# A change to a kernel

A Trainium2 kernel in Tile. Each change is traced through the code before it is run; then its result is given, and at the end why.

## The inputs

From the reference program:

~~~python
D_MODEL = 1024
BATCH = 1
SEQ = 1024
DEPTH = 2
N_MIXERS = 2
N_RET = (DEPTH + 1) // 2
N_S5 = DEPTH // 2
RET_HEADS = 4
RET_DK = D_MODEL // RET_HEADS
RET_DV = 2 * RET_DK
RET_QK = RET_HEADS * RET_DK
RET_V = RET_HEADS * RET_DV
RET_PROJ = 2 * RET_QK + 2 * RET_V
RET_CHUNK = 128
ROPE_BASE = 10000.0
S5_GROUP = 16
S5_GROUPS = D_MODEL // S5_GROUP
S5_STATE = 64
DT_MIN = 1e-3
DT_MAX = 1e-1
D_FF = 2816
CONV_W = 3
EPS = 1e-6
kernel_name = "hybrid_retention_s5_convffn_adaln"
~~~

The reference program's inputs, by name, type and shape:

~~~text
x: float32 [1, 1024, 1024]
c: float32 [1, 1024]
pos: int32 [1, 1024]
ada_w: float32 [2, 1024, 6144]
ada_b: float32 [2, 6144]
ret_w_in: float32 [1, 1024, 6144]
ret_w_out: float32 [1, 2048, 1024]
s5_w_in: float32 [1, 1024, 1024]
s5_lam_re: float32 [1, 64, 64]
s5_lam_im: float32 [1, 64, 64]
s5_log_dt: float32 [1, 64]
s5_b_re: float32 [1, 64, 64, 16]
s5_b_im: float32 [1, 64, 64, 16]
s5_c_re: float32 [1, 64, 16, 64]
s5_c_im: float32 [1, 64, 16, 64]
s5_d: float32 [1, 1024]
s5_w_glu: float32 [1, 1024, 2048]
ffn_w_up: float32 [2, 1024, 5632]
ffn_conv_w: float32 [2, 3, 1, 2816]
ffn_conv_b: float32 [2, 2816]
ffn_w_down: float32 [2, 2816, 1024]
final_norm_g: float32 [1024]
~~~

## The kernel

This version passes the check below. Parts that the changes do not touch are left out, as marked.

~~~python
import math
from contextlib import ExitStack
import numpy as np
import concourse.bass as bass
import concourse.tile as tile
from concourse import mybir
from concourse._compat import with_exitstack
F32 = mybir.dt.float32
F32R = mybir.dt.float32r
I32 = mybir.dt.int32
AF = mybir.ActivationFunctionType
ALU = mybir.AluOpType
PSUM = bass.MemoryType.PSUM
P = 128
T = 1024
D = 1024
KT = D // P
HW = 512
HEADS = 4
DK = 256
DV = 512
CH = 128
NCH = T // CH
MID = 4
FF = 2816
NFF = FF // P
G = 64
SS = 64
GI = 16
EPS = 1e-6
# ... lines 31 to 34 left out
MAGIC = 12582912.0
PI_LO = 3.1415925
HALF_PI = float(np.float32(math.pi / 2.0))
GELU_C = math.sqrt(2.0 / math.pi)
C_ID = 0
C_MASK = C_ID + P
C_KS = C_MASK + HEADS * P
C_EPS = C_KS + HEADS
C_FREQ = C_EPS + HEADS
C_SGN = C_FREQ + 1
C_NSGN = C_SGN + 1
C_IDX = C_NSGN + 1
C_EYE = C_IDX + P
C_HPI = C_EYE + GI
C_END = C_HPI + 1
def log_gamma():
    return np.log1p(-np.exp2(-5.0 - np.arange(HEADS, dtype=np.float64))).astype(np.float32).astype(np.float64)
# ... lines 52 to 69 left out
def trunk_kernel(ctx: ExitStack, tc: tile.TileContext, x, c, pos, ada_w, ada_b, ret_w_in, ret_w_out,
# ... lines 71 to 74 left out
    NS = 33
    slots_p = ctx.enter_context(tc.tile_pool(name="slots", bufs=1))
    w_p = ctx.enter_context(tc.tile_pool(name="w", bufs=5))
    a_p = ctx.enter_context(tc.tile_pool(name="ada", bufs=1))
    t_p = ctx.enter_context(tc.tile_pool(name="tmp", bufs=1))
    k_p = ctx.enter_context(tc.tile_pool(name="const", bufs=1))
    s_p = ctx.enter_context(tc.tile_pool(name="small", bufs=3))
    ps_p = ctx.enter_context(tc.tile_pool(name="ps", bufs=1, space=PSUM))
    V = nc.vector
    A = nc.scalar
    PE = nc.tensor
    GP = nc.gpsimd
    SP = nc.sync
    free = list(range(NS))
    where = {}
    def take(dt=F32, name="s", newest=False):
        i = free.pop(-1 if newest else 0)
        t = slots_p.tile([P, T], dt, tag=f"s{i}", name=name)
        where[id(t)] = (i, t)
        return t
    def drop(*ts):
        for t in ts:
            free.append(where.pop(id(t))[0])
    def bank(i, name="bk"):
        return ps_p.tile([P, HW], F32, tag=f"b{i}", name=name)
    class Rot:
        def __init__(self, ids):
            self.ids, self.i = ids, 0
        def __call__(self, name="bk"):
            b = bank(self.ids[self.i % len(self.ids)], name)
            self.i += 1
            return b
    def gp_tt(out, in0, in1, op):
        GP.tensor_tensor(out=out, in0=in0, in1=in1, op=op)
    def gp_ts(out, in0, c_):
        GP.tensor_scalar(out=out, in0=in0, scalar1=c_, scalar2=1.0, op0=ALU.mult, op1=ALU.mult)
    def hsl(h):
        return slice(h * HW, (h + 1) * HW)
    def f(ap):
        return ap.bitcast(F32)
    def cols8(w, c0):
        return w[:, c0:c0 + P].rearrange("(k p) n -> p k n", p=P)
# ... lines 117 to 140 left out
    NB = NFF // 2
# ... lines 142 to 156 left out
    class Stream:
        RAW = 3
        BUFS = 5
        def __init__(self):
            self.items = list(weight_list())
            self.raw, self.hl = {}, {}
            self.nd = self.nsp = self.ng = self.use = 0
        def loads(self, upto=None):
            top = min(self.nsp + self.RAW, len(self.items))
            if upto is not None:
                top = min(top, upto)
            while self.nd < top:
                _, ap, k = self.items[self.nd]
                r = w_p.tile([P, T], F32, tag="wr", name="wr", bufs=self.RAW)
                SP.dma_start(out=r.rearrange("p (k n) -> p k n", k=k), in_=ap)
                self.raw[self.nd] = r
                self.nd += 1
        def split(self, later=None):
# ... lines 175 to 179 left out
            hi = w_p.tile([P, T], F32R, tag="whi", name="whi", bufs=self.BUFS)
            lo = w_p.tile([P, T], F32R, tag="wlo", name="wlo", bufs=self.BUFS)
# ... lines 182 to 185 left out
            self.nsp += 1
        def get(self, key, n=1, more=False):
            while self.nsp < self.ng + n:
                self.split()
            assert self.items[self.ng][0] == key, (self.items[self.ng][0], key)
            got = [self.hl.pop(self.ng + i) for i in range(n)]
            self.ng += n
            self.use = n + (self.use if more else 0)
            return got if n > 1 else got[0]
        def done(self, n=1):
            self.use -= n
        def pump(self):
            self.loads()
            if self.nsp < min(self.ng + self.BUFS - self.use, len(self.items)):
                self.split()
    W = Stream()
    bgq = []
    def bg(n=1):
        while n and bgq:
            try:
                next(bgq[0])
                n -= 1
            except StopIteration:
                bgq.pop(0)
    def tick(n=1):
        W.pump()
        bg(n)
    def bg_drain():
        while bgq:
            bg(1)
    cst = k_p.tile([P, C_END], F32, name="cst")
    A.dma_start(out=cst[:, 0:P], in_=const[:, 0:P])
    ident = cst[:, C_ID:C_ID + P]
    ones = k_p.tile([P, 1], F32, name="ones")
    V.memset(ones, 1.0)
    mhalf = k_p.tile([P, 4], F32, name="mhalf")
    V.memset(mhalf, -0.5)
    warm = k_p.tile([P, 1], F32, name="warm")
    A.activation(out=warm, in_=ones, func=AF.Silu)
    xnat = [take(F32, f"xnat{t}") for t in range(8)]
    def x_load(t):
        SP.dma_start(out=xnat[t], in_=x[0, t * P:(t + 1) * P, :])
    x_load(0)
    rows1 = t_p.tile([104, P], F32, tag="tB", name="rows1")
    A.dma_start(out=rows1[0:8], in_=c.rearrange("b (k p) -> (b k) p", p=P))
    A.dma_start(out=rows1[8:104], in_=ada_b.rearrange("l (m p) -> (l m) p", p=P))
    for t in range(1, 8):
        x_load(t)
    cond = k_p.tile([P, 8], F32, name="cond")
    adab = k_p.tile([P, 96], F32, name="adab")
    def cond_in(bk):
        PE.transpose(bk[:, 0:104], rows1, ident[0:104, 0:104])
        A.activation(out=cond, in_=bk[:, 0:8], func=AF.Silu)
        V.tensor_copy(adab, bk[:, 8:104])
    prm = k_p.tile([P, 2, 96], F32, name="prm")
    fing = prm[:, 0, 88:96]
    def convp(l, ff):
        return [prm[:, l, k * NFF + ff:k * NFF + ff + 1] for k in range(4)]
    mods = k_p.tile([P, 12, 8], F32, name="mods")
    def ada_slab(l, m, kt):
        return ada_w[l, kt * P:(kt + 1) * P, m * D:(m + 1) * D]
    def ada_acc(eng, acc, raw, kt, first):
        o = acc if first else raw
        if first or eng is GP:
            eng.tensor_scalar(out=o, in0=raw, scalar1=cond[:, kt:kt + 1], scalar2=1.0, op0=ALU.mult, op1=ALU.mult)
            if not first:
                eng.tensor_tensor(out=acc, in0=acc, in1=raw, op=ALU.add)
        else:
            eng.scalar_tensor_tensor(out=acc, in0=raw, scalar=cond[:, kt:kt + 1], in1=acc, op0=ALU.mult, op1=ALU.add)
    def ada_fin(acc, l, m, bk):
        i = l * 6 + m
        for k in range(8):
            PE.matmul(bk[:, k:k + 1], lhsT=acc[:, k * P:(k + 1) * P], rhs=ones, start=True, stop=True)
        V.tensor_tensor(out=mods[:, i, :], in0=bk[:, 0:8], in1=adab[:, i * 8:(i + 1) * 8], op=ALU.add)
        if m in (1, 4):
            V.tensor_scalar(out=mods[:, i, :], in0=mods[:, i, :], scalar1=1.0, scalar2=None, op0=ALU.add)
    def mod(l, m, kt):
        return mods[:, l * 6 + m, kt:kt + 1]
    def ada_bg(order, nb):
        seq = [(l, m, kt) for l, m in order for kt in range(8)]
        raws = {}
        def load(i):
            if i < len(seq):
                raws[i] = a_p.tile([P, D], F32, tag="ar", name="ar", bufs=2)
                SP.dma_start(out=raws[i], in_=ada_slab(*seq[i]))
# ... lines 271 to 273 left out
        for i, (l, m, kt) in enumerate(seq):
            load(i + 1)
            if kt == 0:
                acc = a_p.tile([P, D], F32, tag="aacc", name="aacc")
# ... lines 278 to 284 left out
    def plain(t, h):
        return t[:, hsl(h)]
    def chalf(t, h):
        return t.rearrange("p (t c) -> p t c", t=8)[:, :, h * 64:(h + 1) * 64]
    def chalf_n(t, h):
        return t.rearrange("p (t c) -> p c t", t=8)[:, h * 64:(h + 1) * 64, :]
    def as_sel(ap, sel):
        if sel is chalf:
            return ap.rearrange("p (t c) -> p t c", t=8)
        if sel is chalf_n:
            return ap.rearrange("p (c t) -> p c t", t=8)
        return ap
    class Norm:
        def __init__(self, sel):
            self.sel = sel
            self.acc = a_p.tile([P, 2, HW], F32, tag="aacc", name="nacc")
            self.sq = a_p.tile([P, 2, HW], F32, tag="ar", name="ar", bufs=2)
            self.n = 0
            self.xn = None
            self.run = None
        def add(self, h, m, xt, last=False):
            xv = self.sel(xt, h)
            acc = self.acc[:, h, :]
            if m == 0:
                A.activation(out=as_sel(acc, self.sel), in_=xv, func=AF.Square)
            else:
                sq = self.sq[:, self.n % 2, :]
                self.n += 1
                A.activation(out=as_sel(sq, self.sel), in_=xv, func=AF.Square)
                if last:
                    V.tensor_tensor(out=acc, in0=acc, in1=sq, op=ALU.add)
                else:
                    gp_tt(acc, acc, sq, ALU.add)
        def rstd(self, h, bk):
            for i in range(4):
                PE.matmul(bk[:, i:i + 1], lhsT=self.acc[:, h, i * P:(i + 1) * P], rhs=ones, start=True, stop=True)
            ve = s_p.tile([P, 4], F32, tag="ve", name="ve")
            V.tensor_scalar(out=ve, in0=bk[:, 0:4], scalar1=1.0 / D, scalar2=EPS, op0=ALU.mult, op1=ALU.add)
            rs = s_p.tile([P, 4], F32, tag="rs", name="rs")
            GP.tensor_tensor(out=rs, in0=ve, in1=mhalf, op=ALU.pow)
            return rs
        def steps(self, h, xs, l, ms, dst, bk_s, bk_r):
            rs = self.rstd(h, bank(bk_s))
            yield
            br = bank(bk_r)
            for i in range(4):
                PE.matmul(br[:, i * P:(i + 1) * P], lhsT=rs[:, i:i + 1].to_broadcast([P, P]), rhs=ident,
                          start=True, stop=True)
            rb = as_sel(br, self.sel)
            if self.xn is None:
                t0 = a_p.tile([P, 2, HW], F32, tag="ar", name="ar", bufs=2)
                self.extra = take(F32, "nx")
                self.xn = [t0[:, 0, :], t0[:, 1, :], self.extra[:, 0:HW], self.extra[:, HW:T]]
            yield
            for k in range(9):
                if k < 8:
                    if len(dst) <= k:
                        dst.extend(new_h(1))
                    xn = as_sel(self.xn[k % 4], self.sel)
                    V.tensor_tensor(out=xn, in0=self.sel(xs[k], h), in1=rb, op=ALU.mult)
                    if k % 2:
                        A.activation(out=self.sel(dst[k][0], h), in_=xn, func=AF.Identity, scale=mod(l, ms + 1, k), bias=mod(l, ms, k))
                    A.activation(out=xn, in_=xn, func=AF.Identity, scale=mod(l, ms + 1, k), bias=mod(l, ms, k))
                if k:
                    j = k - 1
                    xn = as_sel(self.xn[j % 4], self.sel)
                    hi, lo = self.sel(dst[j][0], h), self.sel(dst[j][1], h)
                    if j % 2 == 0:
                        V.tensor_copy(hi, xn)
                    if j < 7:
                        gp_tt(lo, xn, f(hi), ALU.subtract)
                    else:
                        V.tensor_tensor(out=lo, in0=xn, in1=f(hi), op=ALU.subtract)
                yield
            if h == 1:
                drop(self.extra)
        def start(self, *args):
            self.run = self.steps(*args)
        def step(self, n=1):
            while n and self.run is not None:
                n -= 1
                try:
                    next(self.run)
                except StopIteration:
                    self.run = None
        def flush(self):
            self.step(99)
        def mid(self, i):
            return lambda: self.step((0, 1, 2, 3)[i])
        def end(self, i):
            self.step((1, 2, 2, 9)[i])
    def modulate(sel, h, k, xn, hh, l, ms, dst):
        A.activation(out=hh, in_=xn, func=AF.Identity, scale=mod(l, ms + 1, k), bias=mod(l, ms, k))
        hi, lo = sel(dst[k][0], h), sel(dst[k][1], h)
        V.tensor_copy(hi, hh)
        if k % 2:
            gp_tt(lo, hh, f(hi), ALU.subtract)
        else:
            V.tensor_tensor(out=lo, in0=hh, in1=f(hi), op=ALU.subtract)
    def new_h(n=8):
        return [(take(F32R, "hh"), take(F32R, "hl")) for _ in range(n)]
    def mm3(bk, lh, ll, rh, rl, first, last):
        PE.matmul(bk, lhsT=lh, rhs=rh, start=first, stop=False)
        PE.matmul(bk, lhsT=lh, rhs=rl, start=False, stop=False)
        PE.matmul(bk, lhsT=ll, rhs=rh, start=False, stop=last)
    def gemm(bk, w, act, h, cols=slice(0, P), sel=plain, mid=None, ks=None, part=(True, True)):
        wh, wl = w
        ks = ks or range(len(act))
        o = as_sel(bk, sel)
        for k in ks:
            ah, al = sel(act[k][0], h), sel(act[k][1], h)
            mm3(o, wh[:, k, cols], wl[:, k, cols], ah, al, part[0] and k == ks[0], part[1] and k == ks[-1])
            if mid is not None and k == MID:
                mid()
    def wrap_angle(ang, k, E, p=None):
        E.tensor_scalar(out=k, in0=ang, scalar1=INV_2PI, scalar2=MAGIC, op0=ALU.mult, op1=ALU.add)
        E.tensor_scalar(out=k, in0=k, scalar1=-MAGIC, scalar2=1.0, op0=ALU.add, op1=ALU.mult)
        for c_ in (TWO_PI_1, TWO_PI_2, TWO_PI_3):
            if E is GP:
                E.tensor_scalar(out=p, in0=k, scalar1=-c_, scalar2=1.0, op0=ALU.mult, op1=ALU.mult)
                E.tensor_tensor(out=ang, in0=ang, in1=p, op=ALU.add)
            else:
                E.scalar_tensor_tensor(out=ang, in0=k, scalar=-c_, in1=ang, op0=ALU.mult, op1=ALU.add)
    def clamp_angle(ang):
        V.tensor_scalar(out=ang, in0=ang, scalar1=-PI_LO, scalar2=PI_LO, op0=ALU.max, op1=ALU.min)
    def reduce_angle(ang, k):
        wrap_angle(ang, k, V)
        clamp_angle(ang)
    hpi = cst[:, C_HPI:C_HPI + 1]
    def cos_sin(ang, k, cos, sin, sgn=1.0):
        A.activation(out=sin, in_=ang, func=AF.Sin, scale=sgn)
        V.scalar_tensor_tensor(out=k, in0=ang, scalar=-1.0, in1=ang, op0=ALU.mult, op1=ALU.max)
        A.activation(out=cos, in_=k, func=AF.Sin, scale=-1.0, bias=hpi)
    def g_out(bk, j, hf, sg):
        for i in range(2):
            A.activation(out=sg[hf * 2 + i].rearrange("p (v t) -> p v t", v=4)[:, j, :],
                         in_=bk[:, i * 256:(i + 1) * 256], func=AF.Silu)
    PBLK = 256
    ada_blk, blk_res = {}, {}
    def blk_load(b):
        ts = [take(F32, "blk") for _ in range(4)]
        for kt in range(8):
            SP.dma_start(out=ts[kt // 2][:, (kt % 2) * HW:(kt % 2 + 1) * HW].rearrange("p (m n) -> p m n", m=2),
                         in_=ada_w[0, kt * P:(kt + 1) * P, 0:2 * D].rearrange("p (m n) -> p m n", m=2)
                         [:, :, b * PBLK:(b + 1) * PBLK])
        ada_blk[b] = ts
    def blk_acc(b, between=None):
        ts = ada_blk.pop(b)
        if b % 2:
            acc = a_p.tile([P, 2, HW], F32, tag="ar", name="ar", bufs=2)
        else:
            acc = a_p.tile([P, 2, HW], F32, tag="aacc", name="bacc")
# ... lines 437 to 450 left out
    def blk_fin(b, bk):
        acc = blk_res.pop(b)
        for j in range(4):
            PE.matmul(bk[:, j:j + 1], lhsT=acc[:, j * P:(j + 1) * P], rhs=ones, start=True, stop=True)
        def adds():
            for m in (0, 1):
                V.tensor_tensor(out=mods[:, m, b * 2:b * 2 + 2], in0=bk[:, m * 2:m * 2 + 2],
                                in1=adab[:, m * 8 + b * 2:m * 8 + b * 2 + 2], op=ALU.add)
            V.tensor_scalar(out=mods[:, 1, b * 2:b * 2 + 2], in0=mods[:, 1, b * 2:b * 2 + 2], scalar1=1.0, scalar2=None, op0=ALU.add)
        return adds
# ... lines 461 to 464 left out
    ssq = k_p.tile([P, 8], F32, name="ssq")
    junk = t_p.tile([P, T], F32, tag="tA", name="junk")
# ... lines 467 to 469 left out
    for h in range(2):
        ve = s_p.tile([P, 4], F32, tag="ve", name="ve")
        rs = s_p.tile([P, 4], F32, tag="rs", name="rs")
        bks = [bank(k) for k in range(8)]
        for i in range(4):
# ... lines 475 to 479 left out
            else:
                st = s_p.tile([P, 2, 6], F32, tag="xst", name="xst")
                for j in range(2):
                    V.bn_stats(st[:, j, :], xnat[t][:, hsl(j)])
                mv = s_p.tile([P, 2], F32, tag="xmv", name="xmv")
# ... lines 485 to 487 left out
        V.tensor_scalar(out=ve, in0=ssq[:, h * 4:h * 4 + 4], scalar1=1.0 / D, scalar2=EPS, op0=ALU.mult, op1=ALU.add)
# ... lines 489 to 502 left out
    A.activation(out=rbs[:, HW:T], in_=br, func=AF.Copy)
# ... lines 504 to 506 left out
    hT = []
    xn8 = [[t_p.tile([P, 2, HW], F32, tag=tg, name="xn") for tg in tgs] for tgs in (("tC", "tD"), ("tA", "tB"))]
    def xn4(b, i):
        return xn8[b % 2][i // 2][:, i % 2, :]
    gb = [[bank(1 + j * 2 + h) for h in range(2)] for j in range(3)]
    pairs = [(k, h) for k in range(2) for h in range(2)]
    def blk_xn(b):
        for i, (k, h) in enumerate(pairs):
            eng = V if h else GP
            eng.tensor_tensor(out=xn4(b, i), in0=xT[2 * b + k][:, hsl(h)], in1=rbs[:, hsl(h)], op=ALU.mult)
# ... lines 517 to 530 left out
    def blk_mm(b, j):
        wh, wl = ws[j]
        for k in (2 * b, 2 * b + 1):
            for h in range(2):
                mm3(gb[j][h], wh[:, k, :], wl[:, k, :], hT[k][0][:, hsl(h)], hT[k][1][:, hsl(h)], k == 0, k == 7)
# ... lines 536 to 544 left out
    ws = [W.get(("g", 0, j), more=(j > 0)) for j in range(3)]
    SP.dma_start(out=cst[:, P:C_END], in_=const[:, P:C_END])
    SP.dma_start(out=posi, in_=pos.to_broadcast([P, T]))
    lam = t_p.tile([G, 4, SS], F32, tag="tE", name="lam")
    ldt = k_p.tile([G, 3], F32, name="ldt")
# ... lines 550 to 552 left out
    def blk_next(b):
        blk_xn(b)
        adds = blk_fin(b, bank(7 if b % 2 else 0))
        if b < 3:
            blk_acc(b + 1, {1: adds})
        else:
            adds()
        blk_mod(b)
    for b in range(4):
# ... lines 562 to 572 left out
        if b == 2:
            cosT, sinT = take(F32, "cos"), take(F32, "sin")
            kang = t_p.tile([P, T], F32, tag="tB", name="kang")
# ... lines 576 to 580 left out
        A.dma_start(out=x_d[k], in_=xT[k])
    drop(*xT, rbs, posi)
    def s5_decay():
        cos_sin(ang, kang, cosT, sinT)
        drop(ang)
        V.memset(ldt[:, 1:2], math.e)
        GP.tensor_tensor(out=ldt[:, 2:3], in0=ldt[:, 1:2], in1=ldt[:, 0:1], op=ALU.pow)
        gp_ts(lam[:, 2, :], lam[:, 0, :], ldt[:, 2:3])
        gp_ts(lam[:, 3, :], lam[:, 1, :], ldt[:, 2:3])
        yield
        for i in range(4):
            cs = slice(i * 16, (i + 1) * 16)
            GP.tensor_tensor(out=lam[:, 2, cs], in0=ldt[:, 1:2].to_broadcast([G, 16]), in1=lam[:, 2, cs], op=ALU.pow)
            yield
    def tables_in():
        rows2 = t_p.tile([96, P], F32, tag="tC", name="rows2")
# ... lines 597 to 599 left out
        rows3 = t_p.tile([88, P], F32, tag="tD", name="rows3")
# ... lines 601 to 610 left out
    GB = Rot([0, 1])
    B_S, B_KT, B_O, B_OT, B_ST = 4, 5, 6, 7, (2, 3)
    ada_rest = ada_bg([(0, 2), (0, 4), (0, 3), (0, 5), (1, 1), (1, 0), (1, 2), (1, 4), (1, 3), (1, 5)], GB)
    def g_unit(h, j, sg):
        w = W.get(("g", h, j))
        for hf in range(2):
            bk = GB()
            gemm(bk, w, hT, hf, mid=bg if h == 0 else None)
            g_out(bk, j, hf, sg)
            tick(2 if h == 0 else 1)
    def rot_unit(key, h, j, dst):
        w = W.get((key, h, j))
        for hf in range(2):
# ... lines 624 to 630 left out
            else:
                tmp = t_p.tile([P, 2, HW], F32, tag="tA", name="rtmp")
# ... lines 633 to 640 left out
        bk = GB()
# ... lines 642 to 650 left out
        A.activation(out=vt[:, 0:512], in_=bk, func=AF.Copy)
        V.tensor_tensor(out=vt[:, 512:1024], in0=bk, in1=f(vt[:, 0:512]), op=ALU.subtract)
        H.v[ci] = vt
    def qk_chunk(t, ci):
        return t[ci // 4 - (2 - len(t))].rearrange("p (d t) -> p d t", d=2)[:, :, (ci % 4) * P:(ci % 4 + 1) * P]
    def s1(H, ci):
# ... lines 657 to 661 left out
        if r == 0 or ci == 0:
            H.pf = t_p.tile([P, 2, P], F32, tag="tE", name="pf")
            H.pp = t_p.tile([P, 2, 2, P], F32R, tag="tD", name="pp")
            H.kk = t_p.tile([P, 2, 2, 256], F32R, tag="tB", name="kk")
            H.qq = t_p.tile([P, 2, 2, 2, P], F32R, tag="tC", name="qq")
        pf = H.pf[:, r, :]
        V.tensor_tensor(out=pf, in0=st[:, 0:P], in1=cst[:, C_MASK + H.h * P:C_MASK + (H.h + 1) * P], op=ALU.mult)
        ph, pl = H.pp[:, r, 0, :], H.pp[:, r, 1, :]
        V.tensor_copy(ph, pf)
        V.tensor_tensor(out=pl, in0=pf, in1=f(ph), op=ALU.subtract)
# ... lines 672 to 686 left out
    def s2(H, ci):
# ... lines 688 to 698 left out
        if r == 0:
            H.on = t_p.tile([P, 2, HW], F32, tag="tA", name="on")
        bs = s_p.tile([P, 6], F32, tag="bs", name="bs")
        V.bn_stats(bs, ob)
        mv = s_p.tile([P, 2], F32, tag="mv", name="mv")
        V.bn_aggr(mv, bs)
        ve = s_p.tile([P, 1], F32, tag="gve", name="gve")
        V.tensor_tensor(out=ve, in0=mv[:, 1:2], in1=cst[:, C_EPS + H.h:C_EPS + H.h + 1], op=ALU.add)
        rs = s_p.tile([P, 1], F32, tag="grs", name="grs")
# ... lines 708 to 726 left out
    def s2_norm(H):
        ci, ob, mv, rs = H.n
        r = ci % 2
        nb = s_p.tile([P, 1], F32, tag="gnb", name="gnb")
        V.scalar_tensor_tensor(out=nb, in0=mv[:, 0:1], scalar=-1.0, in1=rs, op0=ALU.mult, op1=ALU.mult)
        A.activation(out=H.on[:, r, :], in_=ob, func=AF.Identity, scale=rs, bias=nb)
        H.o[ci] = H.on[:, r, :]
    def s3(H, ci):
        on = H.o.pop(ci)
        tb = bank(B_OT)
        for v in range(4):
            PE.transpose(tb[:, v * P:(v + 1) * P], on[:, v * P:(v + 1) * P], ident)
        sg = H.sg[ci // 2].rearrange("p (v t) -> p v t", v=4)[:, :, (ci % 2) * P:(ci % 2 + 1) * P]
        V.tensor_tensor(out=sg, in0=sg, in1=tb.rearrange("p (v t) -> p v t", v=4), op=ALU.mult)
        if ci % 2:
            cp = ci // 2
            A.dma_start(out=act_d[H.h * 4:(H.h + 1) * 4, :, cp * 256:(cp + 1) * 256].rearrange("v p t -> p v t"),
                        in_=H.sg[cp].rearrange("p (v t) -> p v t", v=4))
            drop(H.sg[cp])
    def new_head(h, sg=None):
        H = Head()
        H.h = h
        H.v, H.P, H.K, H.Q, H.o = {}, {}, {}, {}, {}
        H.ng = 0
        H.sg = sg or [take(F32, f"sg{i}") for i in range(4)]
        return H
    def next_g(H):
        g_unit(H.h, H.ng, H.sg)
        H.ng += 1
    SPW = 4 * P + 4 * 72 + 8
    O_Y1, O_Y2, O_Q1, O_Q2 = 0, P, 2 * P, 3 * P
    O_AR, O_AI, O_RR, O_RI = 4 * P, 4 * P + 72, 4 * P + 144, 4 * P + 216
    O_TH = 4 * P + 288
# ... lines 760 to 767 left out
    r8 = k_p.tile([P, G], F32, name="r8")
    sgn = cst[:, C_SGN:C_SGN + 1]
    nsgn = cst[:, C_NSGN:C_NSGN + 1]
    def tt(o, a, b, op):
        V.tensor_tensor(out=o, in0=a, in1=b, op=op)
    def s5_params():
        sm = take(F32, "s5small")
        x1, x2 = take(F32, "x1"), take(F32, "x2")
        ct = t_p.tile([P, T], F32, tag="tC", name="ct")
# ... lines 777 to 781 left out
        lam2 = t_p.tile([G, 4, 2, SS], F32, tag="tB", name="lam2")
# ... lines 783 to 810 left out
        A.activation(out=ai_[:, 0:576], in_=ang[:, 0:576], func=AF.Sin)
        V.scalar_tensor_tensor(out=kk[:, 0:576], in0=ang[:, 0:576], scalar=-1.0, in1=ang[:, 0:576], op0=ALU.mult, op1=ALU.max)
        A.activation(out=ar_[:, 0:576], in_=kk[:, 0:576], func=AF.Sin, scale=-1.0, bias=hpi)
# ... lines 814 to 839 left out
        def put(o, w, src):
            SP.dma_start(out=s5p_d[:, :, o:o + w].rearrange("j p w -> p j w"), in_=src)
# ... lines 842 to 847 left out
        V.tensor_scalar(out=g2(nr), in0=r4[:, :, 1, :], scalar1=-1.0, scalar2=None, op0=ALU.add)
# ... lines 849 to 900 left out
    def s5_weights():
        sev = take(F32, "sev")
        ev0, ev1 = sev[:, 0:HW], sev[:, HW:T]
        ta, tb = (a_p.tile([P, T], F32, tag="ar", name="ar", bufs=2) for _ in range(2))
        kq = tb[:, HW:T]
        eye = cst[0:GI, C_EYE:C_EYE + GI].rearrange("p (o j) -> p o j", o=1).to_broadcast([GI, 8, GI])
        def load(j):
            sp = a_p.tile([P, SPW], F32, tag="aacc", name="sp")
            SP.dma_start(out=sp, in_=s5p_d[j])
            db = s_p.tile([GI, P], F32, tag="db", name="db", bufs=1)
            SP.dma_start(out=db, in_=s5_d[0:1, j * P:(j + 1) * P].to_broadcast([GI, P]))
            return sp, db
# ... lines 913 to 923 left out
                def outer(n, oa, ob, y1, y2, perm):
                    sh = [P, 4, n, GI]
                    av = ga(oa)[:, gs, 0:n].rearrange("p g (k o) -> p g k o", o=1).to_broadcast(sh)
                    bv = ga(ob)[:, gs, 0:n].rearrange("p g (k o) -> p g k o", o=1).to_broadcast(sh)
                    yv = gi(y1)[:, gs, :].rearrange("p g (o i) -> p g o i", o=1).to_broadcast(sh)
                    zv = gi(y2)[:, gs, :].rearrange("p g (o i) -> p g o i", o=1).to_broadcast(sh)
                    m = 4 * n * GI
                    pat = "p (g i k) -> p g k i" if perm else "p (g k i) -> p g k i"
                    gp_tt(ta[:, 0:m].rearrange(pat, g=4, k=n), av, yv, ALU.mult)
                    gp_tt(tb[:, 0:m].rearrange(pat, g=4, k=n), bv, zv, ALU.mult)
                    gp_tt(ta[:, 0:m], ta[:, 0:m], tb[:, 0:m], ALU.add)
# ... lines 935 to 994 left out
    H = new_head(0, sg0)
# ... lines 996 to 999 left out
    def load_act(b, res):
        raw = {}
        def load(v):
            if v < 4:
                raw[v] = a_p.tile([P, T], F32, tag="ar", name="ar", bufs=2)
                SP.dma_start(out=raw[v], in_=act_d[b * 4 + v])
# ... lines 1006 to 1008 left out
        for v in range(4):
# ... lines 1010 to 1015 left out
            yield
    def xadd(dst, bk, g, src):
        V.scalar_tensor_tensor(out=dst, in0=bk, scalar=g, in1=src, op0=ALU.mult, op1=ALU.add)
    RB = Rot([0, 1])
    xs = []
    def ro_half(w, act, b, m, hf):
        bk = RB()
        gemm(bk, w, act, hf, slice((m % 2) * P, (m % 2 + 1) * P))
        pv = bk.rearrange("p (c t) -> p c t", t=8)
        dst = chalf_n(xs[m], hf)
        src = xp[m][:, hsl(hf)].rearrange("p (c t) -> p c t", t=8) if b == 0 else dst
        xadd(dst, pv, mod(0, 2, m), src)
    def ro_unit(act, b, mp):
        w = W.get(("ro", b, mp))
        for m in (2 * mp, 2 * mp + 1):
            xs.append(take(F32, f"x{m}")) if b == 0 else None
            for hf in range(2):
                ro_half(w, act, b, m, hf)
                tick()
            if b == 0:
                drop(xp[m])
    for h in range(HEADS):
# ... lines 1038 to 1048 left out
        H.wv = W.get(("v", h, 0, 0), 4)
# ... lines 1050 to 1055 left out
        N = late = None
        for ci in range(NCH):
# ... lines 1058 to 1067 left out
            elif h + 1 < HEADS:
                if N is None:
                    drop(*H.q, *H.k)
                    N = new_head(h + 1)
                g_unit(N.h, N.ng, N.sg)
                N.ng += 1
            else:
                RB = Rot([0, 1, 5] if ci < NCH - 1 else [2, 3, 4, 5, 0, 1])
# ... lines 1076 to 1099 left out
        H = N
# ... lines 1101 to 1104 left out
    for b in range(1, HEADS):
# ... lines 1106 to 1109 left out
        if b + 1 < HEADS:
            nxt = []
            bgq.append(load_act(b + 1, nxt))
            for mp in range(4):
                ro_unit(act, b, mp)
        else:
            ws = W.get(("ro", b, 0), 4)
            nrm = Norm(chalf)
            hT = []
            for hf in range(2):
                for m in range(8):
                    ro_half(ws[m // 2], act, b, m, hf)
                    nrm.add(hf, m, xs[m], last=(m == 7))
                    if m % 2:
                        if hf:
                            W.done()
                        tick()
                    if hf and m:
                        nrm.step(1 if m < 3 else 2)
                nrm.flush()
                nrm.start(hf, xs, 0, 3, hT, 6, 7)
    for a_, b_ in act:
        drop(a_, b_)
    if stop == "ret":
        nrm.flush()
        for k in range(8):
            SP.dma_start(out=out[0, k * P:(k + 1) * P, :], in_=xs[k])
        return
    def ffn(l, finish, extra):
        UB = DB = Rot([0, 1, 2, 3, 4, 5])
        E = []
        for tag in ("tA", "tD"):
            e = t_p.tile([P, 1280], F32, tag=tag, name="E")
            e3 = e.rearrange("p (t c) -> p t c", c=P)
            GP.memset(e3[:, 0:2, 0:1], 0.0)
            E.append(e3)
        t1 = t_p.tile([P, 2, HW], F32, tag="tB", name="t1")
        t2 = t_p.tile([P, 2, HW], F32, tag="tC", name="t2")
        acts = {}
        def gate_half(w, ff, hf, mid=None):
            bk = UB()
            gemm(bk, w, hT, hf, sel=chalf, mid=mid)
            e = E[ff % 2]
            b3 = as_sel(bk, chalf)
            A.activation(out=e[:, 2:10, hf * 64:(hf + 1) * 64], in_=b3, func=AF.Copy)
            n = 64 - hf
            A.activation(out=e[:, 0:2, hf * 64 + 1:hf * 64 + 1 + n], in_=b3[:, 6:8, 0:n], func=AF.Copy)
        def val_half(w, ff, hf, mid=None):
            bk = UB()
            gemm(bk, w, hT, hf, sel=chalf, mid=mid)
            w0_, w1_, w2_, cb = convp(l, ff)
            e = E[ff % 2]
            cs = slice(hf * 64, (hf + 1) * 64)
            a, s_ = t1[:, hf, :], t2[:, hf, :]
            a3 = as_sel(a, chalf)
            V.tensor_scalar(out=a3, in0=e[:, 2:10, cs], scalar1=w2_, scalar2=None, op0=ALU.mult)
            V.scalar_tensor_tensor(out=a3, in0=e[:, 1:9, cs], scalar=w1_, in1=a3, op0=ALU.mult, op1=ALU.add)
            V.scalar_tensor_tensor(out=a3, in0=e[:, 0:8, cs], scalar=w0_, in1=a3, op0=ALU.mult, op1=ALU.add)
            A.activation(out=s_, in_=a, func=AF.Silu, bias=cb)
            V.tensor_tensor(out=s_, in0=s_, in1=bk, op=ALU.mult)
            if ff not in acts:
                acts[ff] = (take(F32R, "fh"), take(F32R, "fl"))
            hi, lo = acts[ff]
            A.activation(out=hi[:, hsl(hf)], in_=s_, func=AF.Copy)
            V.tensor_tensor(out=lo[:, hsl(hf)], in0=s_, in1=f(hi[:, hsl(hf)]), op=ALU.subtract)
        def up(b):
            for ff in (2 * b, 2 * b + 1):
                wg = W.get(("ug", l, ff))
                for hf in range(2):
                    gate_half(wg, ff, hf, bg)
                    tick()
                wv = W.get(("uv", l, ff))
                for hf in range(2):
                    val_half(wv, ff, hf, bg)
                    tick()
        def lead():
            ws = []
            for hf in range(2):
                for i in range(4):
                    if hf == 0:
                        ws.append(W.get(("uv" if i % 2 else "ug", l, i // 2), more=(i > 0)))
                        W.pump()
                    (val_half if i % 2 else gate_half)(ws[i], i // 2, hf, nrm.mid(i))
                    nrm.end(i)
                    if hf:
                        W.done()
                        tick()
                nrm.flush()
        def down_mm(ws, ffs, m, hf):
            bk = DB()
            n = len(ffs)
            for i, ff in enumerate(ffs):
                wh, wl = ws[i]
                mm3(bk, wh[:, 0, m * P:(m + 1) * P], wl[:, 0, m * P:(m + 1) * P],
                    acts[ff][0][:, hsl(hf)], acts[ff][1][:, hsl(hf)], i == 0, i == n - 1)
            return bk
        lead()
        for b in range(NB - 2):
            up(b + 1)
            ffs = (2 * b, 2 * b + 1)
            ws = W.get(("dn", l, ffs[0]), 2)
            for m in range(8):
                for hf in range(2):
# ... lines 1213 to 1224 left out
        ws = W.get(("dn", l, ffs[0]), 4)
        finish(lambda m, hf: down_mm(ws, ffs, m, hf))
        for ff in ffs:
            drop(*acts.pop(ff))
    def finish0(dm):
        nonlocal hT, nrm
        hT = []
        nrm = Norm(chalf)
        for hf in range(2):
            for m in range(8):
                v = chalf(xs[m], hf)
                xadd(v, as_sel(dm(m, hf), chalf), mod(0, 5, m), v)
                nrm.add(hf, m, xs[m], last=(m == 7))
                if hf:
                    A.dma_start(out=x_d[m], in_=xs[m])
                if m % 2:
                    tick()
                if hf and m:
                    nrm.step(1 if m < 3 else 2)
            nrm.flush()
            nrm.start(hf, xs, 1, 0, hT, 6, 7)
    bgq.append(s5_weights())
    ffn(0, finish0, True)
    if stop == "ffn0":
        nrm.flush()
        for k in range(8):
            SP.dma_start(out=out[0, k * P:(k + 1) * P, :], in_=xs[k])
        return
    S5 = {}
    def s5_load_p(j):
        d = S5[j] = {nm: take(F32, nm) for nm in ("P1", "P2", "C", "S")}
        SP.dma_start(out=d["P1"], in_=p1_d[j])
        SP.dma_start(out=d["C"], in_=cs_d[j, 0])
        SP.dma_start(out=d["S"], in_=cs_d[j, 1])
    def s5_load_u(j):
        u = S5[j]["U"] = take(F32, "U")
        SP.dma_start(out=u.rearrange("p (g c) -> p g c", g=8),
                     in_=u_d[j].rearrange("(g i) t c -> (i t) g c", i=GI))
    def s5_swap(j):
        p1, p2 = (S5[j][nm].rearrange("p (g s q) -> p g s q", g=8, s=2) for nm in ("P1", "P2"))
        for i in range(2):
            GP.tensor_scalar(out=p2[:, :, i, :], in0=p1[:, :, 1 - i, :], scalar1=1.0, scalar2=1.0,
                             op0=ALU.mult, op1=ALU.mult)
    def s5_load_y(j):
        d = S5[j]
        for nm in ("TT", "W1", "W2"):
            d[nm] = take(F32, nm)
        SP.dma_start(out=d["TT"], in_=t_d[j])
        SP.dma_start(out=d["W1"], in_=w1_d[j])
        SP.dma_start(out=d["W2"][0:SS], in_=w1_d[j, SS:P])
        SP.dma_start(out=d["W2"][SS:P], in_=w1_d[j, 0:SS])
    us, wi = {}, {}
    def in_half(j, hf, mid=None):
        if hf == 0:
            us[j] = take(F32, "u")
        u = us[j]
        bk = GB()
        gemm(bk, wi[j], hT, hf, sel=chalf, mid=mid)
        A.activation(out=chalf(u, hf), in_=as_sel(bk, chalf), func=AF.Copy)
        if hf:
            A.dma_start(out=u_d[j].rearrange("p t c -> p (t c)"), in_=u)
            drop(us.pop(j))
    PB, YB = Rot([2, 3, 4, 5]), Rot([6, 7])
    def gc(t, g):
        return t[:, g * P:(g + 1) * P]
    def s5_p(j):
        d = S5[j]
        for hf in range(2):
            p1, p2 = PB(), PB()
            for pb, nm in ((p1, "P1"), (p2, "P2")):
                for g in range(4):
                    PE.matmul(gc(pb, g), lhsT=gc(d[nm], hf * 4 + g), rhs=gc(d["U"], hf * 4 + g), start=True, stop=True)
            a, b = t12[:, 0, :], t12[:, 1, :]
            C, S = d["C"][:, hsl(hf)], d["S"][:, hsl(hf)]
# ... lines 1299 to 1309 left out
        for nm in ("P1", "P2", "C", "S"):
            drop(d.pop(nm))
    ysd, pend = {}, []
    def gelu(a, yb, o):
        A.activation(out=a, in_=yb, func=AF.Square, scale=math.sqrt(0.044715))
        V.scalar_tensor_tensor(out=a, in0=a, scalar=1.0, in1=yb, op0=ALU.add, op1=ALU.mult)
        A.activation(out=a, in_=a, func=AF.Tanh, scale=GELU_C)
        V.scalar_tensor_tensor(out=o, in0=a, scalar=1.0, in1=yb, op0=ALU.add, op1=ALU.mult)
    def s5_y(j):
        d = S5.pop(j)
        ys = ysd[j] = a_p.tile([P, 2, HW], F32, tag="ar", name="ar", bufs=2)
        ge = a_p.tile([P, 2, HW], F32, tag="aacc", name="ge")
        for hf in range(2):
# ... lines 1323 to 1332 left out
        for nm in ("TT", "W1", "W2", "U"):
            drop(d[nm])
    def y_store(j):
        A.dma_start(out=y_d[j].rearrange("(g i) t c -> (i t) g c", i=GI),
                    in_=ysd.pop(j).rearrange("p h (g c) -> p (h g) c", g=4))
    yr, yl = {}, [[], []]
    def y_load(j):
        yr[j] = a_p.tile([P, T], F32, tag="ar", name="ar", bufs=2)
        SP.dma_start(out=yr[j], in_=y_d[j].rearrange("p t c -> p (t c)"))
    def y_split(j):
        r = yr.pop(j)
        for hf in range(2):
            t = take(F32R, "y", len(yl[0]) == 3)
            hi, lo = t[:, 0:HW], t[:, HW:T]
            src = chalf(r, hf)
            A.activation(out=as_sel(hi, chalf), in_=src, func=AF.Copy, scale=0.5)
            V.scalar_tensor_tensor(out=as_sel(lo, chalf), in0=src, scalar=0.5, in1=as_sel(f(hi), chalf),
                                   op0=ALU.mult, op1=ALU.subtract)
            yl[hf].append((hi, lo, t))
    whole = lambda t, h: t
    LEAD = 4
    s5_load_p(0)
    s5_swap(0)
    for hf in range(2):
        for j in range(LEAD):
            if hf == 0:
                wi[j] = W.get(("si", j), more=(j > 0))
                W.pump()
            in_half(j, hf, nrm.mid(j))
            nrm.end(j)
            if hf:
                W.done()
                W.pump()
                if j == 1:
                    s5_load_u(0)
                    s5_load_y(0)
        if hf == 0:
            nrm.flush()
            drop(*xs)
    t12 = t_p.tile([P, 2, HW], F32, tag="tA", name="t12")
    z = t_p.tile([P, 2, HW], F32, tag="tB", name="z")
    z1 = t_p.tile([P, 2, HW], F32, tag="tC", name="z1")
    z2 = t_p.tile([P, 2, HW], F32, tag="tD", name="z2")
    for zz in (z1, z2):
        GP.memset(zz.rearrange("p h (g c) -> p (h g) c", g=4)[:, :, 0:1], 0.0)
    wg, gbank = {}, {}
    R8 = Rot([0, 1, 2, 3, 4, 5])
    def glu_part(key, ks):
        if key not in wg:
            wg[key] = W.get(key, more=len(wg) > 0)
        for hf in range(2):
            if (key, hf) not in gbank:
                gbank[key, hf] = R8()
            gemm(gbank[key, hf], wg[key], yl[hf], 0, sel=whole, ks=ks, part=(0 in ks, 7 in ks))
# ... lines 1387 to 1396 left out
        for jj, hf in fill[j]:
# ... lines 1398 to 1420 left out
    xs = [take(F32, f"x{k}") for k in range(8)]
# ... lines 1422 to 1431 left out
    gh = k_p.tile([P, 8], F32, name="gh")
    V.tensor_scalar(out=gh, in0=mods[:, 8, :], scalar1=0.5, scalar2=None, op0=ALU.mult)
    gt = t_p.tile([P, 2, HW], F32, tag="tB", name="gt")
    gv = t_p.tile([P, 2, HW], F32, tag="tC", name="gv")
    nrm = None
    def glu_out(m, hf, ba, bb):
        th, v = gt[:, hf, :], gv[:, hf, :]
        A.activation(out=th, in_=bb, func=AF.Tanh, scale=0.5)
        V.scalar_tensor_tensor(out=v, in0=th, scalar=1.0, in1=ba, op0=ALU.add, op1=ALU.mult)
        xv = chalf(xs[m], hf)
        xadd(xv, as_sel(v, chalf), gh[:, m:m + 1], xv)
        nrm.add(hf, m, xs[m], last=(m == 7))
    R6 = Rot([6, 7] + [0, 1, 2, 3, 4, 5] * 8)
    def glu_half(w, hf, mid=None):
        bk = R6()
        gemm(bk, w, yl[hf], 0, sel=whole, mid=mid)
        return bk
    hT = []
    nrm = Norm(chalf)
    for m in range(6):
        for hf in range(2):
            bs = []
            for nm in ("gb", "ga"):
# ... lines 1455 to 1458 left out
                else:
                    if hf == 0:
                        wg[nm, m] = W.get((nm, m), more=(m < 2 or nm == "ga"))
                    bs.append(glu_half(wg[nm, m], hf))
            glu_out(m, hf, *bs[::-1])
            W.pump()
        if m < 2:
            W.done(2)
    for hf in range(2):
        for m in (6, 7):
            bs = []
            for nm in ("gb", "ga"):
                if hf == 0:
                    wg[nm, m] = W.get((nm, m), more=(m == 7 or nm == "ga"))
                    W.pump()
                i = 2 * (m - 6) + (nm == "ga")
                bs.append(glu_half(wg[nm, m], hf, nrm.mid(i)))
                nrm.end(i)
            glu_out(m, hf, *bs[::-1])
            if hf:
                W.done(2)
                W.pump()
                W.pump()
        for _, _, t in yl[hf]:
            drop(t)
        nrm.flush()
        nrm.start(hf, xs, 1, 3, hT, 6, 7)
    if stop == "s5":
        nrm.flush()
        for k in range(8):
            SP.dma_start(out=out[0, k * P:(k + 1) * P, :], in_=xs[k])
        return
    def finish1(dm):
        n = Norm(plain)
        xn = [take(F32, f"xn{k}") for k in range(8)]
        nat = [take(F32, "nat") for _ in range(8)]
        def tposes(i, hb, hf, bk, ks):
            for m in ks:
                c0 = hf * HW + i * P
                PE.transpose(bk[:, (m % 4) * P:(m % 4 + 1) * P], xn[m][:, c0:c0 + P], ident)
        def evac(i, hb, hf, bk, rs):
            o = nat[hf * 4 + i][:, hsl(hb)]
            if hb:
                A.activation(out=o, in_=bk, func=AF.Copy, scale=rs[:, i:i + 1])
            else:
                V.tensor_scalar(out=o, in0=bk, scalar1=rs[:, i:i + 1], scalar2=None, op0=ALU.mult)
        def store(i, hf):
            r0 = hf * HW + i * P
            SP.dma_start(out=out[0, r0:r0 + P, :], in_=nat[hf * 4 + i])
        R = Rot([0, 1, 2, 3, 6, 7])
        for hf in range(2):
# ... lines 1510 to 1526 left out
        R = Rot(list(range(8)))
# ... lines 1528 to 1534 left out
_INS = ["x", "c", "pos", "ada_w", "ada_b", "ret_w_in", "ret_w_out", "s5_w_in", "s5_lam_re", "s5_lam_im",
        "s5_log_dt", "s5_b_re", "s5_b_im", "s5_c_re", "s5_c_im", "s5_d", "s5_w_glu", "ffn_w_up",
        "ffn_conv_w", "ffn_conv_b", "ffn_w_down", "final_norm_g"]
def build(arrays, stop=None):
    import concourse.bacc as bacc
    nc = bacc.Bacc("TRN2", target_bir_lowering=False, num_devices=1, dynamic_dma_scratch_size=1024)
    args = []
    for name in _INS + ["const"]:
        a = arrays[f"in_{name}"]
        args.append(nc.dram_tensor(f"in_{name}", a.shape, mybir.dt.from_np(a.dtype), kind="ExternalInput").ap())
    args.append(nc.dram_tensor("out_0", (1, T, D), F32, kind="ExternalOutput").ap())
    with tile.TileContext(nc) as tc:
        trunk_kernel(tc, *args, stop=stop)
    return nc
def kernel(**inputs):
    from concourse.bass_utils import run_bass_kernel_spmd
    arrays = {f"in_{n}": np.ascontiguousarray(inputs[n]) for n in _INS}
    arrays["in_const"] = shape_constants()
    nc = build(arrays)
    r = run_bass_kernel_spmd(nc, [arrays], core_ids=[0])
    return r.results[0]["out_0"]
~~~

## The check

Each version is built for the chip and then run in the instruction-level simulator with its race detector on. The run must end, and the outputs must be finite and agree with the reference within bounds. A version can fail by a data race, a semaphore race, a deadlock, NaN or inf, wrong values, a read of memory that it has not written, or a refusal by the build. The simulator fills memory that was never written with NaN and refuses most reads of bytes that still belong to an earlier tile. Tile gives a tile its slot at its first write; tiles of one tag take their slots in the order in which the code first writes them, while other ready work may be reordered; a deadlock over slots is found when the kernel is built.

## Change 1, to the kernel above

~~~diff
--- before.py
+++ after.py
@@ -301,7 +301,7 @@
             self.sq = a_p.tile([P, 2, HW], F32, tag="ar", name="ar", bufs=2)
             self.n = 0
             self.xn = None
-            self.run = None
+            self.run = []
         def add(self, h, m, xt, last=False):
             xv = self.sel(xt, h)
             acc = self.acc[:, h, :]
@@ -359,28 +359,21 @@
             if h == 1:
                 drop(self.extra)
         def start(self, *args):
-            self.run = self.steps(*args)
+            self.run.append(self.steps(*args))
         def step(self, n=1):
-            while n and self.run is not None:
-                n -= 1
+            while n and self.run:
                 try:
-                    next(self.run)
+                    next(self.run[0])
+                    n -= 1
                 except StopIteration:
-                    self.run = None
+                    self.run.pop(0)
         def flush(self):
             self.step(99)
-        def mid(self, i):
-            return lambda: self.step((0, 1, 2, 3)[i])
-        def end(self, i):
-            self.step((1, 2, 2, 9)[i])
-    def modulate(sel, h, k, xn, hh, l, ms, dst):
-        A.activation(out=hh, in_=xn, func=AF.Identity, scale=mod(l, ms + 1, k), bias=mod(l, ms, k))
-        hi, lo = sel(dst[k][0], h), sel(dst[k][1], h)
-        V.tensor_copy(hi, hh)
-        if k % 2:
-            gp_tt(lo, hh, f(hi), ALU.subtract)
-        else:
-            V.tensor_tensor(out=lo, in0=hh, in1=f(hi), op=ALU.subtract)
+        def behind(self, m):
+            if m and m != 2:
+                self.step()
+        def lead(self, k):
+            self.step((1, 1, 2, 1, 2, 1, 2, 2)[k])
     def new_h(n=8):
         return [(take(F32R, "hh"), take(F32R, "hl")) for _ in range(n)]
     def mm3(bk, lh, ll, rh, rl, first, last):
@@ -396,6 +389,11 @@
             mm3(o, wh[:, k, cols], wl[:, k, cols], ah, al, part[0] and k == ks[0], part[1] and k == ks[-1])
             if mid is not None and k == MID:
                 mid()
+    def gemm_group(bks, ws, act, h, sel, step):
+        for k in range(KT):
+            for bk, (wh, wl) in zip(bks, ws):
+                mm3(as_sel(bk, sel), wh[:, k, :], wl[:, k, :], sel(act[k][0], h), sel(act[k][1], h), k == 0, k == 7)
+            step(k)
     def wrap_angle(ang, k, E, p=None):
         E.tensor_scalar(out=k, in0=ang, scalar1=INV_2PI, scalar2=MAGIC, op0=ALU.mult, op1=ALU.add)
         E.tensor_scalar(out=k, in0=k, scalar1=-MAGIC, scalar2=1.0, op0=ALU.add, op1=ALU.mult)
@@ -1124,9 +1122,8 @@
                         if hf:
                             W.done()
                         tick()
-                    if hf and m:
-                        nrm.step(1 if m < 3 else 2)
-                nrm.flush()
+                    if hf:
+                        nrm.behind(m)
                 nrm.start(hf, xs, 0, 3, hT, 6, 7)
     for a_, b_ in act:
         drop(a_, b_)
@@ -1146,17 +1143,17 @@
         t1 = t_p.tile([P, 2, HW], F32, tag="tB", name="t1")
         t2 = t_p.tile([P, 2, HW], F32, tag="tC", name="t2")
         acts = {}
-        def gate_half(w, ff, hf, mid=None):
+        def up_mm(w, hf):
             bk = UB()
-            gemm(bk, w, hT, hf, sel=chalf, mid=mid)
+            gemm(bk, w, hT, hf, sel=chalf, mid=bg)
+            return bk
+        def gate_out(bk, ff, hf):
             e = E[ff % 2]
             b3 = as_sel(bk, chalf)
             A.activation(out=e[:, 2:10, hf * 64:(hf + 1) * 64], in_=b3, func=AF.Copy)
             n = 64 - hf
             A.activation(out=e[:, 0:2, hf * 64 + 1:hf * 64 + 1 + n], in_=b3[:, 6:8, 0:n], func=AF.Copy)
-        def val_half(w, ff, hf, mid=None):
-            bk = UB()
-            gemm(bk, w, hT, hf, sel=chalf, mid=mid)
+        def val_out(bk, ff, hf):
             w0_, w1_, w2_, cb = convp(l, ff)
             e = E[ff % 2]
             cs = slice(hf * 64, (hf + 1) * 64)
@@ -1176,25 +1173,26 @@
             for ff in (2 * b, 2 * b + 1):
                 wg = W.get(("ug", l, ff))
                 for hf in range(2):
-                    gate_half(wg, ff, hf, bg)
+                    gate_out(up_mm(wg, hf), ff, hf)
                     tick()
                 wv = W.get(("uv", l, ff))
                 for hf in range(2):
-                    val_half(wv, ff, hf, bg)
+                    val_out(up_mm(wv, hf), ff, hf)
                     tick()
         def lead():
             ws = []
+            for i in range(4):
+                ws.append(W.get(("uv" if i % 2 else "ug", l, i // 2), more=(i > 0)))
+                W.pump()
             for hf in range(2):
-                for i in range(4):
-                    if hf == 0:
-                        ws.append(W.get(("uv" if i % 2 else "ug", l, i // 2), more=(i > 0)))
-                        W.pump()
-                    (val_half if i % 2 else gate_half)(ws[i], i // 2, hf, nrm.mid(i))
-                    nrm.end(i)
-                    if hf:
-                        W.done()
-                        tick()
-                nrm.flush()
+                for grp in ((0, 1, 2, 3),) if hf == 0 else ((0, 1), (2, 3)):
+                    bks = [UB() for _ in grp]
+                    gemm_group(bks, [ws[i] for i in grp], hT, hf, chalf, nrm.lead if hf == 0 else lambda k: nrm.step())
+                    for i, bk in zip(grp, bks):
+                        (val_out if i % 2 else gate_out)(bk, i // 2, hf)
+                        if hf:
+                            W.done()
+                            tick()
         def down_mm(ws, ffs, m, hf):
             bk = DB()
             n = len(ffs)
@@ -1239,9 +1237,8 @@
                     A.dma_start(out=x_d[m], in_=xs[m])
                 if m % 2:
                     tick()
-                if hf and m:
-                    nrm.step(1 if m < 3 else 2)
-            nrm.flush()
+                if hf:
+                    nrm.behind(m)
             nrm.start(hf, xs, 1, 0, hT, 6, 7)
     bgq.append(s5_weights())
     ffn(0, finish0, True)
@@ -1274,16 +1271,18 @@
         SP.dma_start(out=d["W2"][0:SS], in_=w1_d[j, SS:P])
         SP.dma_start(out=d["W2"][SS:P], in_=w1_d[j, 0:SS])
     us, wi = {}, {}
-    def in_half(j, hf, mid=None):
+    def in_out(bk, j, hf):
         if hf == 0:
             us[j] = take(F32, "u")
         u = us[j]
-        bk = GB()
-        gemm(bk, wi[j], hT, hf, sel=chalf, mid=mid)
         A.activation(out=chalf(u, hf), in_=as_sel(bk, chalf), func=AF.Copy)
         if hf:
             A.dma_start(out=u_d[j].rearrange("p t c -> p (t c)"), in_=u)
             drop(us.pop(j))
+    def in_half(j, hf):
+        bk = GB()
+        gemm(bk, wi[j], hT, hf, sel=chalf)
+        in_out(bk, j, hf)
     PB, YB = Rot([2, 3, 4, 5]), Rot([6, 7])
     def gc(t, g):
         return t[:, g * P:(g + 1) * P]
@@ -1353,22 +1352,23 @@
     LEAD = 4
     s5_load_p(0)
     s5_swap(0)
+    for j in range(LEAD):
+        wi[j] = W.get(("si", j), more=(j > 0))
+        W.pump()
+    LB = Rot([0, 1, 2, 3, 4, 5])
     for hf in range(2):
-        for j in range(LEAD):
-            if hf == 0:
-                wi[j] = W.get(("si", j), more=(j > 0))
-                W.pump()
-            in_half(j, hf, nrm.mid(j))
-            nrm.end(j)
-            if hf:
-                W.done()
-                W.pump()
-                if j == 1:
-                    s5_load_u(0)
-                    s5_load_y(0)
-        if hf == 0:
-            nrm.flush()
-            drop(*xs)
+        for grp in ((0, 1, 2, 3),) if hf == 0 else ((0, 1), (2, 3)):
+            bks = [LB() for _ in grp]
+            gemm_group(bks, [wi[j] for j in grp], hT, hf, chalf, nrm.lead if hf == 0 else lambda k: nrm.step())
+            for j, bk in zip(grp, bks):
+                in_out(bk, j, hf)
+                if hf:
+                    W.done()
+                    W.pump()
+            if hf and grp[0] == 0:
+                drop(*xs)
+                s5_load_u(0)
+                s5_load_y(0)
     t12 = t_p.tile([P, 2, HW], F32, tag="tA", name="t12")
     z = t_p.tile([P, 2, HW], F32, tag="tB", name="z")
     z1 = t_p.tile([P, 2, HW], F32, tag="tC", name="z1")
@@ -1472,8 +1472,8 @@
                     wg[nm, m] = W.get((nm, m), more=(m == 7 or nm == "ga"))
                     W.pump()
                 i = 2 * (m - 6) + (nm == "ga")
-                bs.append(glu_half(wg[nm, m], hf, nrm.mid(i)))
-                nrm.end(i)
+                bs.append(glu_half(wg[nm, m], hf, nrm.step if i > 1 else None))
+                nrm.step()
             glu_out(m, hf, *bs[::-1])
             if hf:
                 W.done(2)
@@ -1481,7 +1481,6 @@
                 W.pump()
         for _, _, t in yl[hf]:
             drop(t)
-        nrm.flush()
         nrm.start(hf, xs, 1, 3, hT, 6, 7)
     if stop == "s5":
         nrm.flush()
~~~

### Trace

1. Hunks, in order.
   - `Norm`: `self.run` becomes a list, `start` appends, and `step` counts only real yields. `mid`, `end` and `modulate` go; `behind` and `lead` come. It touches banks 6 and 7, tags "ar" and "aacc", and slots s0..s32.
   - New `gemm_group`: k outermost over several banks.
   - Retention tail: `behind(m)`, no flush.
   - `ffn`: halves split into `up_mm`, `gate_out` and `val_out`. `lead` fetches four weights first, then runs groups (0,1,2,3) and (0,1),(2,3).
   - `finish0`: `behind(m)`, no flush.
   - S5 lead: `in_out` and `LB` on banks 0..5, with `drop(*xs)` moved.
   - GLU tail: one step per call, no flush.

2. Yields of `steps`. There is one after `rstd`, one after `br`/`xn`, and nine for k=0..8, so 11 in all. The twelfth `next` runs `drop(self.extra)` when h is 1 and raises StopIteration, which pops without lowering n. Pair j is complete (hi and lo) after loop trip k=j+1.

3. Does the first half reach 4 pairs before the lead? In the retention tail with hf=1, `behind` steps for m=1,3,4,5,6,7, six times: rstd, br, k=0..3. hT has four entries and pairs 0..2 are complete. `start(1)` then queues the second generator. `nrm.add(1, 7, ...)` precedes it, so `acc[:, 1]` is fully formed before any `rstd(1)`.

4. Lead with hf=0, table (1,1,2,1,2,1,2,2). Does any matmul read an hT pair not yet written?
   - k=0 reads pair 0; the step does trip 4, completing pair 3.
   - k=1: trip 5, pair 4. k=2: trips 6 and 7, pairs 5 and 6. k=3 reads pair 3; trip 8 completes pair 7.
   - k=4 reads pair 4. StopIteration pops h=0, then rstd and br of h=1 run.
   - k=5: trip 0. k=6: trips 1, 2. k=7: trips 3, 4, so h=1 pairs 0..3 are complete.
   
   Every read at k follows its pair. `act[4]` exists because trip 4 extended `dst` at k=0.

5. Lead with hf=1, group (0,1): k=0 reads pair 0, trip 5 gives pair 4; k=1 pair 5; k=2 pair 6; k=3 trip 8 gives pair 7; k=4 ends the generator and drops `extra`. k=4 reads pair 4, present since k=0. Group (2,3) finds an empty list and `while n and self.run` exits.

6. Are six steps also delivered by the other two producers? `finish0` uses the same `behind`. In the GLU tail with hf=1: i=0 gives rstd, i=1 gives br, i=2 gives trips 0 and 1 (`nrm.step` as mid, then `nrm.step()`), i=3 trips 2 and 3. That is six. With hf=0 the list is empty, so nothing runs. `mid()` calls `step` with its default n=1, which is valid.

7. PSUM. Group hf=0 takes `UB` banks 0,1,2,3, then 4,5, then 0,1. Banks 0 and 1 were read by `gate_out` and `val_out` in code before their second tile. The norm holds 6 and 7, which neither `UB` nor `LB` gives. Four accumulation groups are interleaved, and the Trainium skill's PSUM page says a start clears written-bits over the whole bank; here each group owns its bank, so no start clears another's bits. Bank 7 of h=1 is written after trip 7 of h=0, the last reader of the old `rb`. Eight `UB` calls before and after leave the rotation where it was. `LB` leaves `GB` eight calls behind, an even number over two banks, hence the same phase.

8. Tags "ar" and "aacc". Could a background generator claim them while a queued norm still needs `acc` or `xn`? The first `tick()` in `lead` is after group (0,1) of hf=1, and step 5 ended the norm at its k=4. Before that only `W.pump()` runs, which touches weight tags. `s5_weights` is appended before `ffn(0, ...)` but starts at that tick. S5's `ge`/`ysd` tiles come after its lead. The count of ticks and mid `bg` calls per phase is unchanged, so the generator advances as before.

9. Slots, 33 in all.
   - Retention tail: xs 8, act 8, extra 1, hT 8 so far: 25. After the act drop, full hT makes 25 again, and `acts` of ff 0 and 1 add 4: 29.
   - S5 lead: xs 8, hT 16, extra 1, P1/P2/C/S 4, then `us` 4 in `in_out` with hf=0: 33. `free.pop(0)` just succeeds on the last.
   - hf=1: extra is dropped at k=4, two `us` are dropped, then xs, then U, TT, W1, W2 are taken.
   - GLU: xs 8, yl[1] 8, extra 1, hT 8 = 25 before yl[1] is dropped.
   
   Each drop follows all uses in code, so a new tile waits only on earlier instructions.

10. Is `drop(*xs)` safe in its new place? The last `xs[k]` read of h=1 is trip 7, at k=2 of group (0,1). The stores to `x_d` are in `finish0`. The drop is after the group, so nothing later reads these tiles. `s5_load_u(0)` reads `u_d[0]`, stored in `in_out(bk, 0, 1)` of that same group, earlier in code.

11. Weights. Four gets with more=(i>0) bring `use` to 4, and `pump` splits while nsp < ng+1: four held and one ahead, five buffers. The previous users (`ro`, `dn`, `gb`/`ga`) finish earlier in code, so a split waits on no later matmul. `W.done()` four times returns `use` to 0. Order of keys is unchanged.

12. Convolution state. `gate_out` and `val_out` run in order i=0,1,2,3 per hf: E[0] written, E[0] read, E[1] written, E[1] read. `val_out` at hf=0 reads columns 0..63 of rows 0..1, where column 0 is the memset and 1..63 come from the gate. The arithmetic is that of the old halves.

13. PE queue at k=4: `rstd` of h=1 sits between group matmuls and waits only for earlier squares and adds; `br` waits for `rs`. Trips of h=1 overwrite `xn` after h=0's readers. No wait points forward in code.

14. Removed names: no printed line still calls `mid`, `end`, `modulate`, `gate_half`, `val_half` or `in_half` with a mid. The left-out lines of `finish1`, `blk_mod` and the S5 loop cannot be checked.

15. Weighing: the riskiest new access is the hf=0 group matmul reading hT[k] while the norm is still producing it, closed by the table `(1, 1, 2, 1, 2, 1, 2, 2)` after exactly six earlier steps. The next is the 33-slot peak in the S5 lead, which fits exactly. No printed line leads to a failure, so the forecast is a pass, with the residual doubt on unseen callers.

Verdict before the run: it passes the check (chance of passing: 90 in 100).

### Result

The version passed the check.

## Why change 1 passed

A near version deadlocked:

~~~text
DeadlockException: Deadlock detected!
Tile ar_8003 (needed by I-8023, InstTensorTensor from kernel.py::108) is waiting for a slot of tag 'ar' (without tag= or offset=, a tile's tag is its name) of pool 'ada' (bufs=2); all of that tag's slots are held by ar_7700, ar_8002.
Tile wr_8099 (needed by I-8100, InstDMACopy from kernel.py::171) is waiting for a slot of tag 'wr' (without tag= or offset=, a tile's tag is its name) of pool 'w' (bufs=3); all of that tag's slots are held by wr_7807, wr_8015, wr_8086.
If the tiles on a line above must be live at the same time, raise bufs= for their tag or give some of them another tag.
  line 1552, in kernel: nc = build(arrays)
[cut]
~~~

From that version to this one:

~~~diff
--- before.py
+++ after.py
@@ -391,5 +391,5 @@
                 mid()
     def gemm_group(bks, ws, act, h, sel, step):
-        for k in range(len(act)):
+        for k in range(KT):
             for bk, (wh, wl) in zip(bks, ws):
                 mm3(as_sel(bk, sel), wh[:, k, :], wl[:, k, :], sel(act[k][0], h), sel(act[k][1], h), k == 0, k == 7)
~~~

`gemm_group` starts while `hT` is still growing. The six steps before it (`behind` at m = 1, 3, 4, 5, 6, 7) reach trip k=3, so `dst` holds 4 of 8 entries. `for k in range(KT):` still runs 8 trips, and its `step(k)` appends entry 4 at k=0, before k=4 reads it. The table's 12 steps finish half 0 and bring half 1 to trip 4. Group (0,1) of the second half ends the norm at its k=4, before the first `tick()`.

In the near version, `range(len(act))` is evaluated once, as 4. Only 5 steps run, and half 1's generator has not started. Group (0,1) then adds 8: the pop, `rstd`, `br`, trips 0 to 5. The following `tick()` starts `s5_weights`, whose `ta` and `tb` need both "ar" slots while trip 6 has still to read the norm's tile `t0` (pair 5 sits in `self.xn[1]`, a half of `t0`; pairs 6 and 7 sit in `self.extra`). The message fits: ar_8003, wanted by `gp_tt`, waits on ar_7700 and ar_8002, likely `tb`, `t0` and `ta`. That Pool instruction precedes the norm's remaining `gp_tt`. The "wr" wait is likely a consequence.

The rule comes from the code (`range` fixes its length once) and the message (two "ar" slots). The same line would also have dropped k=4..7 and the k == 7 stop from the first group; not run.

The trace in hindsight. The forecast was right. Steps 4, 5 and 8 decided it: eight trips with 12 steps, the norm ended at k=4 of group (0,1), and the first `tick()` only after that. Step 4 saw that entry 4 appears during the loop, but did not name the fixed `KT` bound as what relies on it. Step 14 and the unchanged background progress in step 8 rested partly on left-out lines; the pass settles those for this build and simulator run, not for a chip.

To carry over. When a loop's body advances a generator that extends the list being consumed, check the bound against the list's length at loop entry, then recount the generator's steps up to the first point where other work can claim its tile tag.
